# A change to a kernel

A Trainium2 kernel in raw Bass. Each change is traced through the code before it is run; then its result is given, and at the end why.

## The inputs

From the reference program:

~~~python
D_MODEL = 1024
BATCH = 1
SEQ = 1024
DEPTH = 2
N_META = 16
CONV_CH = 512
CONV_K = 31
ATT_HEADS = 8
HEAD_DIM = 64
ATT_WIDTH = ATT_HEADS * HEAD_DIM
IDX_HEADS = 8
IDX_DIM = 64
TOPK_MAX = 256
Q_BLOCK = 128
ROPE_THETA = 10000.0
AB_SPLIT_WIDTHS = (CONV_CH, CONV_CH, ATT_WIDTH, ATT_WIDTH, ATT_WIDTH, IDX_HEADS * IDX_DIM, IDX_DIM, IDX_HEADS)
RNN_WIDTH = 1280
RNN_BLOCKS = 10
RNN_BLOCK_W = RNN_WIDTH // RNN_BLOCKS
RNN_CONV_K = 4
RG_C = 8.0
N_GROUPS = 4
EXPERTS_PER_GROUP = 8
N_EXPERTS = N_GROUPS * EXPERTS_PER_GROUP
TOP_K_INNER = 2
D_EXPERT = 512
EXPERT_BLOCK = 128
LN_EPS = 1e-5
DN_ALPHA = (2 * DEPTH) ** 0.25
DN_BETA = (8 * DEPTH) ** -0.25
N_EVEN = (DEPTH + 1) // 2
N_ODD = DEPTH // 2
kernel_name = 'hybrid_conv_dsa_rglru_hmoe'
~~~

The reference program's inputs, by name, type and shape:

~~~text
x: float32 [1, 1024, 1024]
meta_tokens: float32 [16, 1024]
ab_w_in: float32 [1, 1024, 3144]
ab_conv_w: float32 [1, 31, 512]
ab_conv_b: float32 [1, 512]
ab_ln_g: float32 [1, 512]
ab_ln_b: float32 [1, 512]
ab_w_out: float32 [1, 1024, 1024]
c_w_in: float32 [1, 1024, 2560]
c_conv_w: float32 [1, 4, 1280]
c_conv_b: float32 [1, 1280]
c_gate_a_w: float32 [1, 10, 128, 128]
c_gate_a_b: float32 [1, 1280]
c_gate_x_w: float32 [1, 10, 128, 128]
c_gate_x_b: float32 [1, 1280]
c_lambda: float32 [1, 1280]
c_w_out: float32 [1, 1280, 1024]
moe_router_group_w: float32 [2, 1024, 4]
moe_router_group_b: float32 [2, 4]
moe_router_expert_w: float32 [2, 1024, 32]
moe_router_expert_b: float32 [2, 32]
moe_w_gate: float32 [2, 32, 1024, 512]
moe_w_up: float32 [2, 32, 1024, 512]
moe_w_down: float32 [2, 32, 512, 1024]
ln_mix_g: float32 [2, 1024]
ln_mix_b: float32 [2, 1024]
ln_ffn_g: float32 [2, 1024]
ln_ffn_b: float32 [2, 1024]
~~~

## The kernel

This version passes the check below. Parts that the changes do not touch are left out, as marked.

~~~python
from contextlib import ExitStack
import numpy as np
import concourse.bass as bass
from concourse import mybir
ALU = mybir.AluOpType
ACT = mybir.ActivationFunctionType
F32 = mybir.dt.float32
F32R = mybir.dt.float32r
I32 = mybir.dt.int32
U32 = mybir.dt.uint32
X = mybir.AxisListType.X
P = 128
D = 1024
KC = D // P
META = 16
SEQ = 1024
T = META + SEQ
TP = 1044
TC = TP // 3
NB = 1 + SEQ // P
CONV_CH, CONV_K = 512, 31
CT = CONV_CH // P
HEADS, HD = 8, 64
TOPK = 256
VW = HEADS * HD + HEADS
# ... lines 26 to 29 left out
FE = 512
# ... lines 31 to 82 left out
def load_constants(nc, const, const_d):
    with Ctx(nc) as c:
        loaded = c.sem("const_loaded")
        block = c.block()
        @block.sync
        def _(sp):
            sp.dma_start(const[:], const_d).then_inc(loaded, 16)
            sp.wait_ge(loaded, 16)
def load_and_split_h(nc, hT_d, hT_hi, hT_lo, cs, cos_d, sin_d, glu):
    with Ctx(nc) as c:
        raw = c.sb("hT_raw", [P, 2, TP])
        loaded = [c.sem(f"h_loaded{s}") for s in range(2)]
        hi_done, lo_done = c.sem("h_hi"), c.sem("h_lo")
        cs_loaded, glu_zeroed = c.sem("cs_loaded"), c.sem("glu_zeroed")
        block = c.block()
        @block.sync
        def _(sp):
            for k in range(KC):
                if k >= 2:
                    sp.wait_ge(lo_done, k - 1)
                sp.dma_start(raw[:, k % 2, :], hT_d[k]).then_inc(loaded[k % 2], 16)
            sp.dma_start(cs[:, 0, :], cos_d).then_inc(cs_loaded, 16)
            sp.dma_start(cs[:, 1, :], sin_d).then_inc(cs_loaded, 16)
            sp.wait_ge(cs_loaded, 32)
        @block.scalar
        def _(act):
            for k in range(KC):
                act.wait_ge(loaded[k % 2], 16 * (k // 2 + 1))
                act.activation(hT_hi[:, k, :], raw[:, k % 2, :], ACT.Copy).then_inc(hi_done, 1)
        @block.vector
        def _(dve):
            for k in range(KC):
                dve.wait_ge(hi_done, k + 1)
                dve.tensor_tensor(hT_lo[:, k, :], raw[:, k % 2, :], hT_hi[:, k, :].bitcast(F32),
                                  ALU.subtract).then_inc(lo_done, 1)
            dve.memset(glu[:, :, 0:CONV_K - 1], 0.0).then_inc(glu_zeroed, 1)
            dve.wait_ge(glu_zeroed, 1)
            dve.wait_ge(lo_done, KC)
STORE_INC = 4 * 16
def project_pairs(nc, name, hT_hi, hT_lo, w_d, pair0, loops, act_step, step, steps, store=None, extra=None,
                  on_pool=False, beside=None):
    with Ctx(nc) as c:
        raw = c.sb(name + "_w_raw", [P, 2, KC * P])
# ... lines 126 to 131 left out
        hi_done = [c.sem(name + f"_hi{s}") for s in range(2)]
        lo_done = [c.sem(name + f"_lo{s}") for s in range(2)]
# ... lines 134 to 139 left out
        block = c.block()
        @block.sync
        def _(sp):
            def load(p):
                for s in range(2):
                    sp.wait_ge(lo_done[s], p)
                    sp.dma_start(raw[:, s, :], w_d[bass.ds(p + pair0, 1), :, s, :].rearrange("a p n -> (a p) n")
# ... lines 147 to 150 left out
            for s in range(2):
                sp.dma_start(raw[:, s, :], w_d[pair0, :, s, :]).then_inc(w_loaded[s], 16)
# ... lines 153 to 166 left out
        def _(act):
            def split_hi(p, s):
                act.wait_ge(w_loaded[s], 16 * p + 16)
                if not (isinstance(p, int) and p == 0):
                    act.wait_ge(mm_done[s], p)
                act.activation(w_hi[:, s, :], raw[:, s, :], ACT.Copy).then_inc(hi_done[s], 1)
# ... lines 173 to 176 left out
            for s in range(2):
                act.sem_inc(taken[s], 1)
                split_hi(0, s)
            for kind, (a, b) in enumerate(loops):
                last = b == n_pairs
                with act.Fori(a, b - last) as p:
                    for s in range(2):
                        take(kind, p, s)
                        split_hi(p + 1, s)
            for s in range(2):
                take(len(loops) - 1, n_pairs - 1, s)
        def lows_and_steps(eng):
            def split_lo(p, s):
                eng.wait_ge(hi_done[s], p + 1)
                eng.tensor_tensor(w_lo[:, s, :], raw[:, s, :], w_hi[:, s, :].bitcast(F32), ALU.subtract
                                  ).then_inc(lo_done[s], 1)
# ... lines 193 to 201 left out
            for s in range(2):
                split_lo(0, s)
            base = 0
            for kind, (a, b) in enumerate(loops):
                last = b == n_pairs
                with eng.Fori(a, b - last) as p:
                    for s in range(2):
                        split_lo(p + 1, s)
# ... lines 210 to 214 left out
            def _(pool):
                lows_and_steps(pool)
            @block.vector
            def _(dve):
                beside(dve)
        else:
            @block.vector
            def _(dve):
                lows_and_steps(dve)
        @block.tensor
        def _(pe):
            with pe.Fori(0, n_pairs) as p:
                for s in range(2):
                    pe.wait_ge(lo_done[s], p + 1)
                    pe.wait_ge(taken[s], p + 1)
                    for j in range(3):
                        for k in range(KC):
                            a, m = slice(k * P, (k + 1) * P), slice(j * TC, (j + 1) * TC)
                            last = mm3(pe, ps[s][:, j, 0:TC], (w_hi[:, s, a], w_lo[:, s, a]),
                                       (hT_hi[:, k, m], hT_lo[:, k, m]), k == 0, k == KC - 1)
                    last.then_inc(mm_done[s], 1)
def rotary_pairs(nc, name, hT_hi, hT_lo, w_pairs_d, pair0, loops, cs, rot_d, rot0, glu=None, **kw):
# ... lines 237 to 243 left out
    def act_step(act, kind, stage, ps, s, p):
        fn = ACT.Sigmoid if kind != rot_kind and s == 0 else ACT.Copy
        return act.activation(stage[:, s, :].rearrange("p (j n) -> p j n", j=3), ps[:, :, 0:TC], fn)
    def step(eng, ch, kind, stage, t, p):
# ... lines 248 to 253 left out
        ch.link(eng.tensor_tensor(ro[:, 0, :], u[:, 0, :], u[:, 1, :], ALU.subtract))
# ... lines 255 to 258 left out
def project_v(nc, hT_hi, hT_lo, wv_d, v):
    half = VW // 2
    with Ctx(nc) as c:
        raw, hi, lo = c.sb("wv_raw", [P, 2, VW]), c.sb("wv_hi", [P, KC, VW], F32R), c.sb("wv_lo", [P, KC, VW], F32R)
        ps = [c.ps(f"v_ps{s}", [P, 2, 512]) for s in range(2)]
        loaded = [c.sem(f"wv_loaded{s}") for s in range(2)]
        hi_done, lo_done, mm_done, taken = c.sem("wv_hi_done"), c.sem("wv_lo_done"), c.sem("v_mm"), c.sem("v_taken")
        block = c.block()
        @block.sync
        def _(sp):
            for k in range(KC):
                if k >= 2:
                    sp.wait_ge(lo_done, k - 1)
                sp.dma_start(raw[:, k % 2, :], wv_d[k * P:(k + 1) * P, :]).then_inc(loaded[k % 2], 16)
        @block.vector
        def _(dve):
            for k in range(KC):
                dve.wait_ge(hi_done, k + 1)
                dve.tensor_tensor(lo[:, k, :], raw[:, k % 2, :], hi[:, k, :].bitcast(F32), ALU.subtract
                                  ).then_inc(lo_done, 1)
        @block.tensor
        def _(pe):
            for b in range(NB):
                if b >= 2:
                    pe.wait_ge(taken, b - 1)
                m, n = slice(tok0(b), tok0(b) + toks(b)), toks(b)
                for k in range(KC):
                    if b == 0:
                        pe.wait_ge(lo_done, k + 1)
                    for j in range(2):
                        a = slice(j * half, (j + 1) * half)
                        last = mm3(pe, ps[b % 2][0:n, j, 0:half], (hT_hi[:, k, m], hT_lo[:, k, m]),
                                   (hi[:, k, a], lo[:, k, a]), k == 0, k == KC - 1)
                last.then_inc(mm_done, 1)
        @block.scalar
        def _(act):
            for k in range(KC):
                act.wait_ge(loaded[k % 2], 16 * (k // 2 + 1))
                act.activation(hi[:, k, :], raw[:, k % 2, :], ACT.Copy).then_inc(hi_done, 1)
            for b in range(NB):
                n = toks(b)
                act.wait_ge(mm_done, b + 1)
                act.activation(v[0:n, b, :].rearrange("p (j n) -> p j n", j=2), ps[b % 2][0:n, :, 0:half],
                               ACT.Copy).then_inc(taken, 1)
            act.wait_ge(taken, NB)
WIDTH = [tok0(b) + toks(b) for b in range(NB)]
AT = [sum(WIDTH[:b]) for b in range(NB + 1)]
PICKED = [b for b in range(NB) if WIDTH[b] > TOPK]
# ... lines 307 to 311 left out
def index_scores(nc, const, rot_d, v, score):
    with Ctx(nc) as c:
        qi, ki_hi, ki_lo = c.sb("qi", [P, HEADS, TP], F32R), c.sb("ki_hi", [P, TP], F32R), c.sb("ki_lo", [P, TP], F32R)
        wi = c.sb("wi", [P, NB, HEADS])
        relu_out = c.sb("relu_out", [P, 2, TP])
        ps = [c.ps(f"ix_ps{s}", [P, 3 * 512]) for s in range(2)]
        k_loaded, hi_done, hi_copied, lo_done = (c.sem(n) for n in ("ki_loaded", "ix_hi", "ix_copied", "ix_lo"))
        q_loaded = [c.sem(f"qi_loaded{i}") for i in range(HEADS // 2)]
        mm_done, relu_done, add_done, chain = (c.sem(n) for n in ("ix_mm", "ix_relu", "ix_add", "ix_chain"))
        block = c.block()
        raw = ki_lo[:].bitcast(F32)
        @block.sync
        def _(sp):
            for p0 in (0, 64):
                sp.dma_start(raw[p0:p0 + 64, :], head_rows(rot_d, ROT_KI, (0, 1))[:, 0, :]).then_inc(k_loaded, 16)
            for h in range(0, HEADS, 2):
                for p0 in (0, 64):
                    sp.dma_start(qi[p0:p0 + 64, h:h + 2, :].bitcast(F32), head_rows(rot_d, ROT_QI, (h, 2))
                                 ).then_inc(q_loaded[h // 2], 16)
        @block.tensor
        def _(pe):
            pe.wait_ge(lo_done, HEADS + 1)
            pe.wait_ge(hi_copied, HEADS)
            for b in range(NB):
                for h in range(HEADS):
                    n = b * HEADS + h
                    if n >= 2:
                        pe.wait_ge(relu_done, n - 1)
                    for a, w in cut(WIDTH[b]):
                        o, q = ps[n % 2][0:toks(b), a:a + w], qi[:, h, tok0(b):tok0(b) + toks(b)]
                        pe.matmul(o, q, ki_hi[:, a:a + w], start=True, stop=False)
                        last = pe.matmul(o, q, ki_lo[:, a:a + w], start=False, stop=True)
                    last.then_inc(mm_done, 1)
        @block.scalar
        def _(act):
            act.wait_ge(k_loaded, 32)
            act.activation(ki_hi[:], raw[:], ACT.Copy).then_inc(hi_done, 1)
            for h in range(HEADS):
                act.wait_ge(q_loaded[h // 2], 32)
                if h >= 2:
                    act.wait_ge(lo_done, h)
                act.activation(relu_out[64:P, h % 2, :].bitcast(F32R), qi[64:P, h, :].bitcast(F32), ACT.Copy
                               ).then_inc(hi_done, 1)
            for b in range(NB):
                for h in range(HEADS):
                    n = b * HEADS + h
# ... lines 358 to 363 left out
        def _(dve):
            ch = Chain(dve, chain)
            dve.wait_ge(hi_done, 1)
            dve.tensor_tensor(ki_lo[:], raw[:], ki_hi[:].bitcast(F32), ALU.subtract).then_inc(lo_done, 1)
            for h in range(HEADS):
                dve.wait_ge(q_loaded[h // 2], 32)
                dve.tensor_copy(qi[0:64, h, :], qi[0:64, h, :].bitcast(F32)).then_inc(hi_copied, 1)
                dve.wait_ge(hi_done, h + 2)
                dve.tensor_tensor(qi[64:P, h, :], qi[64:P, h, :].bitcast(F32), relu_out[64:P, h % 2, :], ALU.subtract
                                  ).then_inc(lo_done, 1)
            for b in range(NB):
                n = toks(b)
                ins = dve.tensor_scalar(wi[0:n, b, :], v[0:n, b, HEADS * HD:VW], float(np.float32(HEADS ** -0.5)),
                                        HD ** -0.5, ALU.mult, ALU.mult)
            ch.link(ins)
            for b in range(NB):
                q, s = toks(b), score[0:toks(b), AT[b]:AT[b] + WIDTH[b]]
                for h in range(HEADS):
                    n = b * HEADS + h
# ... lines 383 to 389 left out
                dve.wait_ge(add_done, (b + 1) * HEADS)
                own = score[0:q, AT[b] + tok0(b):AT[b] + WIDTH[b]]
                ch.link(dve.tensor_tensor(own, own, const[0:q, C_CAUSAL:C_CAUSAL + q], ALU.add))
class Keys:
# ... lines 394 to 404 left out
    def find(self, ch, counted, bits, score, junk):
        dve, steps = ch.eng, 7
        k, c, keep = self.key[:, 0:NPICK], self.cand[:, 0:NPICK], self.keep[:, 0:NPICK]
        with dve.Fori(0, bits) as i:
# ... lines 409 to 411 left out
            for n, b in enumerate(PICKED):
# ... lines 413 to 424 left out
def conv_and_select(nc, const, cw, glu, score, keys, zero_slots):
    with Ctx(nc) as d:
# ... lines 427 to 433 left out
        block = d.block()
        @block.sync
        def _(sp):
            sp.wait_ge(zero_set, 1)
            zero_slots(sp, zeros).then_inc(slots_zeroed, 16)
            sp.wait_ge(slots_zeroed, 16)
        @block.tensor
        def _(pe):
            for t in range(CT):
                if t >= 2:
                    pe.wait_ge(conv_done, t - 1)
                for j in range(CONV_K):
                    n = t * CONV_K + j
                    pe.wait_ge(diag_done, n + 1)
                    for i in range(3):
                        last = pe.matmul(ps[t % 2][:, 512 * i:512 * i + TC], diag[:, n % DR, :],
                                         glu[:, t, j + i * TC:j + (i + 1) * TC], start=(j == 0), stop=(j == CONV_K - 1))
                    last.then_inc(conv_mm, 1)
        @block.gpsimd
        def _(pool):
            pool.memset(zeros[:], 0.0).then_inc(zero_set, 1)
            for n in range(CT * CONV_K):
                t, j = divmod(n, CONV_K)
                if n >= DR:
                    pool.wait_ge(conv_mm, n - DR + 1)
                pool.tensor_scalar(diag[:, n % DR, :], const[:, C_ID:C_ID + P], cw[:, t, j:j + 1], None, ALU.mult
                                   ).then_inc(diag_done, 1)
        @block.scalar
        def _(act):
            for t in range(CT):
                act.wait_ge(conv_mm, CONV_K * (t + 1))
                act.activation(glu[:, t, 0:TP].rearrange("p (i n) -> p i n", i=3),
                               ps[t % 2][:, :].rearrange("p (i n) -> p i n", i=3)[:, :, 0:TC], ACT.Identity,
                               bias=cw[:, t, CONV_K:CONV_K + 1]).then_inc(conv_done, 1)
            act.wait_ge(conv_done, CT)
        @block.vector
        def _(dve):
            ch = Chain(dve, chain)
            ch.link(dve.memset(one_row[:], 1.0))
            keys.find(ch, counted, KEY_BITS - EARLY_BITS, score, junk)
            keys.floats(ch.link, dve, keys.key[:, 0:NPICK])
            for b in range(NB):
                q, s = toks(b), score[0:toks(b), AT[b]:AT[b] + WIDTH[b]]
                if b in PICKED:
                    n = PICKED.index(b)
                    thr, nd = keys.flo[:, n:n + 1].bitcast(F32), keys.need[:, n:n + 1].bitcast(F32)
                    above = keys.cnt[:, n:n + 1].bitcast(F32)
                    gt, eq, cum = junk[:, 0:WIDTH[b]], junk2[:, 0:WIDTH[b]], cum_[:, 0:WIDTH[b]]
                    dve.tensor_scalar(eq, s, thr, None, ALU.is_equal)
                    ch.link(dve.tensor_scalar(gt, s, thr, 0.0, ALU.is_gt, ALU.add, accum_out=above))
                    dve.tensor_scalar(nd, above, -1.0, float(TOPK), ALU.mult, ALU.add)
                    ch.link(dve.tensor_tensor_scan(cum, one_row[:, 0:WIDTH[b]], eq, 0.0, ALU.mult, ALU.add))
                    ch.link(dve.scalar_tensor_tensor(eq, cum, nd, eq, ALU.is_le, ALU.mult))
                    ch.link(dve.tensor_tensor(gt, gt, eq, ALU.add))
                    ch.link(dve.tensor_scalar(s, gt, -1.0, -NEG, ALU.add, ALU.mult))
                else:
                    ch.link(dve.memset(s, 0.0))
                own = score[0:q, AT[b] + tok0(b):AT[b] + WIDTH[b]]
                ch.link(dve.tensor_tensor(own, own, const[0:q, C_CAUSAL:C_CAUSAL + q], ALU.add))
ORDER = (0, 8, 1, 7, 2, 6, 3, 5, 4)
def attention(nc, rot_d, const, v, score, oT):
    steps = [(h, b) for h in range(HEADS) for b in ORDER]
    N = len(steps)
    with Ctx(nc) as d:
        raw = d.sb("qk_raw", [P, 2, TP])
        qs, k_hi, k_lo = (d.sb(n, [P, 2, TP], F32R) for n in ("q_hi_lo", "k_hi", "k_lo"))
        sm, pr = d.sb("sm", [P, 2, T]), d.sb("pr", [P, 2, T])
        pT = d.sb("pT", [P, 2, NB * P])
        rdiag = d.sb("rdiag", [P, 2, P])
        mx, nmx, den, rden = (d.sb(n, [P, 2]) for n in ("mx", "nmx", "den", "rden"))
        s_ps, t_ps = d.ps("s_ps", [P, 3 * 512]), d.ps("t_ps", [P, 3 * 512])
        o_ps = d.ps("o_ps", [P, 2, 512])
        rsum, rcopied = d.sb("rsum", [P, 2, P]), d.sem("rcopied")
        loaded, hi_done, lo_done = d.sem("qk_loaded"), d.sem("qk_hi"), d.sem("qk_lo")
        s_mm, s_read, exp_done, t_mm, t_taken, pv_mm, o_done, mx_done, rden_done, rdiag_done = (
            d.sem(n) for n in ("s_mm", "s_read", "exp_done", "t_mm", "t_taken", "pv_mm", "o_done", "mx_done",
                               "rden_done", "rdiag_done"))
        block = d.block()
        @block.sync
        def _(sp):
            for h in range(HEADS):
                if h:
                    sp.wait_ge(lo_done, 2 * h)
                for j, row in enumerate((ROT_Q, ROT_K)):
# ... lines 518 to 523 stand in the diff
                h, b = steps[n]
                if n % NB == 0:
                    pe.wait_ge(lo_done, 2 * h + 2)
                if n:
                    pe.wait_ge(s_read, n)
                for a, w in cut(WIDTH[b]):
                    out, q = s_ps[0:toks(b), a:a + w], qs[:, h % 2, tok0(b):tok0(b) + toks(b)]
                    pe.matmul(out, q, k_hi[:, h % 2, a:a + w], start=True, stop=False)
                    last = pe.matmul(out, q, k_lo[:, h % 2, a:a + w], start=False, stop=True)
                last.then_inc(s_mm, 1)
            def turned(n):
                b = steps[n][1]
                q = toks(b)
                pe.wait_ge(exp_done, n + 1)
                if n:
                    pe.wait_ge(t_taken, n)
                for j in range(b + 1):
                    last = pe.transpose(t_ps[0:toks(j), j * P:j * P + q], pr[0:q, n % 2, tok0(j):tok0(j) + toks(j)],
                                        const[0:q, C_ID:C_ID + q])
                last.then_inc(t_mm, 1)
            scores(0)
            scores(1)
            turned(0)
            for n in range(N):
                h, b = steps[n]
                q = toks(b)
                if n + 2 < N:
                    scores(n + 2)
                if n + 1 < N:
                    turned(n + 1)
                pe.wait_ge(t_taken, n + 1)
                if n >= 2:
                    pe.wait_ge(o_done, n - 1)
                for j in range(b + 1):
                    pe.matmul(o_ps[:, n % 2, 0:q], v[0:toks(j), j, (h // 2) * P:(h // 2 + 1) * P],
                              pT[0:toks(j), n % 2, j * P:j * P + q], start=(j == 0), stop=(j == b))
                pe.wait_ge(rdiag_done, n + 1)
                pe.matmul(o_ps[:, n % 2, P:P + q], const[0:q, C_ONE:C_ONE + P], rdiag[0:q, n % 2, 0:q],
# ... lines 562 to 572 stand in the diff
                if n >= 2:
                    act.wait_ge(t_mm, n - 1)
# ... lines 575 to 582 stand in the diff
                h, b = steps[n]
                q = toks(b)
                act.wait_ge(t_mm, n + 1)
                if n >= 2:
                    act.wait_ge(pv_mm, n - 1)
                ins = act.activation(pT[0:META, n % 2, 0:q], t_ps[0:META, 0:q], ACT.Copy)
                if b:
                    ins = act.activation(pT[:, n % 2, P:(b + 1) * P], t_ps[:, P:(b + 1) * P], ACT.Copy)
# ... lines 591 to 598 stand in the diff
                h, b = steps[n]
                rows, q = slice((h % 2) * HD, (h % 2 + 1) * HD), toks(b)
                dve.wait_ge(pv_mm, n + 1)
                if n >= 2:
                    dve.wait_ge(o_done, n - 1)
                dve.tensor_copy(rsum[rows, n % 2, 0:q], o_ps[rows, n % 2, P:P + q]).then_inc(rcopied, 1)
# ... lines 605 to 616 stand in the diff
                dve.wait_ge(s_mm, n + 1)
                if n >= 2:
                    dve.wait_ge(exp_done, n - 1)
                i = slice(n % 2, n % 2 + 1)
                dve.tensor_tensor_reduce(sm[0:q, n % 2, 0:w], s_ps[0:q, 0:w], score[0:q, AT[b]:AT[b] + w], 1.0,
# ... lines 622 to 629 stand in the diff
                h, b = steps[n]
                q, i = toks(b), slice(n % 2, n % 2 + 1)
                if n + 2 < N:
                    biased(n + 2)
                dve.wait_ge(exp_done, n + 1)
                dve.reciprocal(rden[0:q, i], den[0:q, i]).then_inc(rden_done, 1)
                dve.wait_ge(rden_done, n + 1)
                if n >= 2:
                    dve.wait_ge(pv_mm, n - 1)
                dve.tensor_scalar(rdiag[0:q, n % 2, 0:q], const[0:q, C_ID:C_ID + q], rden[0:q, i], None, ALU.mult
# ... lines 640 to 647 stand in the diff
    parts = [(j * TC, min(TC, T - j * TC)) for j in range(3)]
    with Ctx(nc) as c:
        cen, sq = c.sb("cen", [P, CT, T]), c.sb("sq", [P, CT, T])
        std, rstd = c.sb("std", [P, T]), c.sb("rstd", [P, T])
        mu_ps, var_ps = c.ps("mu_ps", [P, 3, 512]), c.ps("var_ps", [P, 3, 512])
        mm, step, act_step, chain = c.sem("cn_mm"), c.sem("cn_dve"), c.sem("cn_act"), c.sem("cn_chain")
        var_done = c.sem("cn_var")
        block = c.block()
        @block.tensor
        def _(pe):
            for src, ps, need in ((conv, mu_ps, None), (sq, var_ps, CT)):
                if need:
                    pe.wait_ge(act_step, need)
                for j, (a, w) in enumerate(parts):
                    for t in range(CT):
                        last = pe.matmul(ps[:, j, 0:w], const[:, C_ONE:C_ONE + P], src[:, t, a:a + w],
                                         start=(t == 0), stop=(t == CT - 1))
                last.then_inc(mm, 1)
        @block.vector
        def _(dve):
            ch = Chain(dve, chain)
            dve.wait_ge(mm, 1)
            for j, (a, w) in enumerate(parts):
                ins = dve.tensor_scalar(std[:, a:a + w], mu_ps[:, j, 0:w], 1.0 / CONV_CH, None, ALU.mult)
            ch.link(ins)
            for t in range(CT):
                dve.tensor_tensor(cen[:, t, :], conv[:, t, 0:T], std[:, :], ALU.subtract).then_inc(step, 1)
            dve.wait_ge(mm, 2)
            dve.wait_ge(step, CT)
            for j, (a, w) in enumerate(parts):
                ins = dve.tensor_scalar(rstd[:, a:a + w], var_ps[:, j, 0:w], 1.0 / CONV_CH, EPS, ALU.mult, ALU.add)
            ch.link(ins)
            dve.sem_inc(var_done, 1)
            dve.wait_ge(act_step, CT + 1)
            ch.link(dve.reciprocal(rstd[:, :], std[:, :]))
            for t in range(CT):
                dve.tensor_tensor(conv[:, t, 0:T], cen[:, t, :], rstd[:, :], ALU.mult).then_inc(step, 1)
        @block.scalar
        def _(act):
            for t in range(CT):
                act.wait_ge(step, t + 1)
                act.activation(sq[:, t, :], cen[:, t, :], ACT.Square).then_inc(act_step, 1)
            for t in range(CT):
                if t == 0:
                    act.wait_ge(var_done, 1)
                    act.activation(std[:, :], rstd[:, :], ACT.Sqrt).then_inc(act_step, 1)
                act.wait_ge(step, CT + t + 1)
                act.activation(aT[:, t, 0:T], conv[:, t, 0:T], ACT.Silu, bias=lnp[:, CT + t:CT + t + 1],
                               scale=lnp[:, t:t + 1]).then_inc(act_step, 1)
            act.wait_ge(act_step, 2 * CT + 1)
LN_STEPS = 6
def layer_norm_rows(dve, ch, x, stat, gb, q, out, var_done, root_done, n):
    for j in range(2):
        ins = dve.bn_stats(stat[0:q, 6 * j:6 * j + 6], x[0:q, 512 * j:512 * j + 512])
# ... lines 702 to 706 left out
    ch.link(dve.tensor_scalar(x[0:q, :], x[0:q, :], stat[0:q, 12:13], stat[0:q, 14:15], ALU.subtract, ALU.mult))
# ... lines 708 to 712 left out
def mix_out(nc, name, const, srcs, w_d, resid_d, gb_d, wr_d, rb_d, h_d, logits, first):
    K = sum(n for _, n in srcs)
    src_tiles, k0 = [], 0
    for arr, n in srcs:
        src_tiles.append((arr, n, slice(k0, k0 + n)))
        k0 += n
    with Ctx(nc) as c:
        raw = c.sb(name + "_raw", [P, 2, D])
# ... lines 721 to 726 left out
        loaded = [c.sem(name + f"_wl{s}") for s in range(2)]
# ... lines 728 to 731 left out
        block = c.block()
        blocks, row0 = list(range(first, NB)), tok0(first)
        @block.sync
        def _(sp):
            for j in range(2):
                sp.dma_start(gb[:, j, :], gb_d[j:j + 1, :].broadcast_to([P, D])).then_inc(p_loaded, 16)
            sp.dma_start(wr[:], wr_d).then_inc(p_loaded, 16)
            sp.dma_start(rb[:], rb_d.broadcast_to([P, NG + NE])).then_inc(p_loaded, 16)
            for k in range(K):
                if k >= 2:
                    sp.wait_ge(w_lo_done, k - 1)
                sp.dma_start(raw[:, k % 2, :], w_d[k * P:(k + 1) * P, :]).then_inc(loaded[k % 2], 16)
            for n, b in enumerate(blocks):
                if n:
                    sp.wait_ge(res_used, n)
                sp.dma_start(res[0:toks(b), :], resid_d[tok0(b):tok0(b) + toks(b), :]).then_inc(r_loaded, 16)
        @block.gpsimd
        def _(pool):
            for n, b in enumerate(blocks):
                pool.wait_ge(normed, n + 1)
                pool.dma_start(h_d[tok0(b) - row0:tok0(b) - row0 + toks(b), :], h[0:toks(b), :]).then_inc(stored, 16)
            pool.wait_ge(stored, 16 * len(blocks))
        @block.scalar
        def _(act):
            def split(n):
# ... lines 757 to 759 left out
                for arr, m, ks in src_tiles:
                    ins = act.activation(x_hi[:, n % 2, ks, 0:toks(b)], arr[:, 0:m, tok0(b):tok0(b) + toks(b)], ACT.Copy)
                ins.then_inc(x_hi_done, 1)
            split(0)
            for k in range(K):
                act.wait_ge(loaded[k % 2], 16 * (k // 2 + 1))
                act.activation(w_hi[:, k, :], raw[:, k % 2, :], ACT.Copy).then_inc(w_hi_done, 1)
            split(1)
            for n, b in enumerate(blocks):
# ... lines 769 to 774 left out
                act.activation(hT[:, :, 0:toks(b)], t_ps[:].rearrange("p a (j n) -> p (a j) n", j=4)[:, :, 0:toks(b)],
                               ACT.Copy).then_inc(t_taken, 1)
        @block.vector
        def _(dve):
            def split(n):
                b = blocks[n]
                dve.wait_ge(x_hi_done, n + 1)
                for arr, m, ks in src_tiles:
                    ins = dve.tensor_tensor(x_lo[:, n % 2, ks, 0:toks(b)], arr[:, 0:m, tok0(b):tok0(b) + toks(b)],
                                            x_hi[:, n % 2, ks, 0:toks(b)].bitcast(F32), ALU.subtract)
                ins.then_inc(x_lo_done, 1)
            split(0)
            for k in range(K):
                dve.wait_ge(w_hi_done, k + 1)
                dve.tensor_tensor(w_lo[:, k, :], raw[:, k % 2, :], w_hi[:, k, :].bitcast(F32), ALU.subtract
# ... lines 790 to 796 left out
            for n, b in enumerate(blocks):
# ... lines 798 to 817 left out
        def _(pe):
            def product(n):
# ... lines 820 to 823 left out
                for k in range(K):
                    if n == 0:
                        pe.wait_ge(w_lo_done, k + 1)
                    for j in range(2):
                        a = slice(512 * j, 512 * j + 512)
# ... lines 829 to 841 left out
            for n, b in enumerate(blocks):
# ... lines 843 to 855 left out
def route(nc, name, const, logits, tok_ids, gates, dest, meta_i, idx, table_d, first):
    nb = NB - first
    B = slice(first, NB)
    with Ctx(nc) as c:
        def t3(n, w):
            return c.sb(name + n, [P, NB, w])
# ... lines 862 to 864 left out
        both, rank, tot = t3("_bo", NE), t3("_rk", NE), t3("_to", NE)
        m1, m2, gs, tmp, idf = (c.sb(name + n, [P, NB, 1]) for n in ("_m1", "_m2", "_gs", "_tm", "_id"))
# ... lines 867 to 874 left out
        block = c.block()
# ... lines 876 to 878 left out
        def _(dve):
# ... lines 880 to 896 left out
            link(dve.tensor_tensor(g_e[:, B, :], logits[:, B, 0:NG], bc(m1, NG), ALU.subtract))
# ... lines 898 to 902 left out
            for g in range(NG):
                s = slice(g * EPG, (g + 1) * EPG)
# ... lines 905 to 910 left out
            link(dve.tensor_tensor(tmp[:, B, :], m2[:, B, :], m1[:, B, :], ALU.subtract))
# ... lines 912 to 918 left out
            if first == 0:
                link(dve.tensor_scalar(both[:, 0, :], both[:, 0, :], tok_ids[:, 2 * NB:2 * NB + 1].bitcast(F32), None, ALU.mult))
# ... lines 921 to 925 left out
            for b in range(first, NB):
# ... lines 927 to 933 left out
            link(dve.tensor_tensor(pst[:], pend[:], nblk[:], ALU.subtract))
# ... lines 935 to 948 left out
        def _(act):
            act.wait_ge(routed, 1)
            act.activation(g_c[:, B, :], g_e[:, B, :], ACT.Exp).then_inc(act_sem, 1)
            act.wait_ge(routed, 2)
            act.activation(tmp[:, B, :], tmp[:, B, :], ACT.Exp).then_inc(act_sem, 1)
        @block.tensor
        def _(pe):
            pe.wait_ge(routed, 3)
            src = both[:, B, :].rearrange("p b e -> p (b e)")
            pe.matmul(ps[0][:, 0:nb * NE], const[:, C_TRI:C_TRI + P], src, start=True, stop=True)
            pe.matmul(ps[1][:, 0:nb * NE], const[:, C_ONE:C_ONE + P], src, start=True, stop=True).then_inc(mm, 1)
        @block.gpsimd
        def _(pool):
# ... lines 962 to 966 left out
            for b in range(first, NB):
                for j in range(2):
                    q = toks(b)
                    pool.indirect_dma_start(table_d, bass.IndirectOffsetOnAxis(dest[0:q, b, j:j + 1].bitcast(U32), 0),
                                            tok_ids[0:q, (NB if first else 0) + b:(NB if first else 0) + b + 1], None).then_inc(scat, 16)
# ... lines 972 to 976 left out
def experts(nc, name, const, h_d, y_d, idx, meta_i, wg_d, wu_d, wd_d):
    CH = 2048
    NCH = 6
    with Ctx(nc) as c:
        raw = c.sb(name + "raw", [P, NCH, CH])
# ... lines 982 to 991 left out
        hi_done = [c.sem(name + f"_hi{i}") for i in range(NCH)]
        lo_done = [c.sem(name + f"_lo{i}") for i in range(NCH)]
# ... lines 994 to 998 left out
        block = c.block()
# ... lines 1000 to 1007 left out
        def _(sp):
            n = count(sp)
            with sp.Fori(0, n) as g:
                e = sp.value_load(meta_i[0:1, bass.ds(g + 1, 1)], min_val=0, max_val=NE - 1)
                for i in range(NCH):
                    sp.wait_ge(lo_done[i], g + 1)
                    rows = KC * P // 2 if i < 4 else FE // 2
                    w, at = ((wg_d, wu_d, wd_d)[i // 2], (i % 2) * (4 if i < 4 else 2))
                    src = w[bass.ds(e, 1), :, :].rearrange("a (p c) n -> (a p) c n", p=P)[:, at:at + (4 if i < 4 else 2), :]
                    sp.dma_start(raw[:, i, :].rearrange("p (c n) -> p c n", c=4 if i < 4 else 2), src).then_inc(landed[i], 16)
        @block.gpsimd
        def _(pool):
            with pool.Fori(0, count(pool)) as g:
                pool.wait_ge(x_tr, g + 1)
                pool.tensor_copy(ix[:], idx[:, bass.ds(g, 1)]).then_inc(ix_done, 1)
                pool.wait_ge(ix_done, g + 1)
                pool.sem_inc(ix_taken, 1)
                pool.indirect_dma_start(x[:], None, h_d, bass.IndirectOffsetOnAxis(ix[:, 0:1].bitcast(U32), 0)
                                        ).then_inc(x_in, 16)
        @block.scalar
        def _(act):
            def split_w(i, g, first=False):
# ... lines 1030 to 1032 left out
                act.activation(w_hi[:, i, :], raw[:, i, :], ACT.Copy).then_inc(hi_done[i], 1)
            def split_x(g):
                act.wait_ge(x_tr, g + 2)
                act.activation(x_hi[:].rearrange("p k n -> p (k n)"), xt_ps[:].rearrange("p a n -> p (a n)"), ACT.Copy
                               ).then_inc(x_hi_done, 1)
            def turn(g, last):
# ... lines 1039 to 1046 left out
                act.activation(h_hi[:].rearrange("p k n -> p (k n)"), ht_ps[:], ACT.Copy).then_inc(h_hi_done, 1)
# ... lines 1048 to 1053 left out
                act.activation(y[:], y_ps[:].rearrange("p a n -> p (a n)"), ACT.Copy).then_inc(y_taken, 1)
# ... lines 1055 to 1067 left out
        def _(dve):
            def split_w(i, g):
                dve.wait_ge(hi_done[i], g + 1)
                dve.tensor_tensor(w_lo[:, i, :], raw[:, i, :], w_hi[:, i, :].bitcast(F32), ALU.subtract
                                  ).then_inc(lo_done[i], 1)
            def split_x(g):
                dve.wait_ge(x_hi_done, g + 1)
                dve.tensor_tensor(x_lo[:].rearrange("p k n -> p (k n)"), xt_ps[:].rearrange("p a n -> p (a n)"),
                                  x_hi[:].rearrange("p k n -> p (k n)").bitcast(F32), ALU.subtract).then_inc(x_lo_done, 1)
            def turn(g, last):
# ... lines 1078 to 1087 left out
                dve.tensor_tensor(h_lo[:].rearrange("p k n -> p (k n)"), ht_ps[:],
                                  h_hi[:].rearrange("p k n -> p (k n)").bitcast(F32), ALU.subtract).then_inc(h_lo_done, 1)
# ... lines 1090 to 1093 left out
            for i in range(NCH):
                dve.sem_inc(lo_done[i], 1)
# ... lines 1096 to 1100 left out
        def _(pe):
# ... lines 1102 to 1107 left out
            def turn(g, is_last):
                pe.wait_ge(x_lo_done, g + 1)
                for m, ps in ((0, g_ps), (1, u_ps)):
                    for k in range(KC):
                        i = 2 * m + k // 4
                        if k % 4 == 0:
                            pe.wait_ge(lo_done[i], g + 2)
                        a = slice((k % 4) * FE, (k % 4 + 1) * FE)
# ... lines 1116 to 1127 left out
                for i in (4, 5):
                    pe.wait_ge(lo_done[i], g + 2)
                    steps = [(k, j, slice((k % 2) * D + j * 512, (k % 2) * D + j * 512 + 512))
# ... lines 1131 to 1142 left out
def combine(nc, name, const, gates, dest, y_d, h_d, gb_d, out_d, hT_hi, hT_lo, first, out0):
    STEPS = 3 + LN_STEPS - 1
    blocks = list(range(first, NB))
    with Ctx(nc) as c:
# ... lines 1147 to 1157 left out
        block = c.block()
        @block.gpsimd
        def _(pool):
            for n, b in enumerate(blocks):
                if n >= 2:
                    pool.wait_ge(normed, n - 1)
                for j in range(2):
                    pool.indirect_dma_start(y[j][0:toks(b), n % 2, :], None, y_d,
                                            bass.IndirectOffsetOnAxis(dest[0:toks(b), b, j:j + 1].bitcast(U32), 0)
                                            ).then_inc(y_l[n % 2], 16)
# ... lines 1168 to 1172 left out
        def _(sp):
            for j in range(2):
                sp.dma_start(gb[:, j, :], gb_d[j:j + 1, :].broadcast_to([P, D])).then_inc(p_l, 16)
            for n, b in enumerate(blocks):
                if n >= 2:
                    sp.wait_ge(normed, n - 1)
                sp.dma_start(r[0:toks(b), n % 2, :], h_d[tok0(b) - out0:tok0(b) - out0 + toks(b), :]).then_inc(r_l[n % 2], 16)
                if n:
                    store(sp, n - 1)
            store(sp, len(blocks) - 1)
            for s in range(2):
                sp.wait_ge(st[s], 16 * len(blocks[s::2]))
        def tv(n, q):
            return t_ps[n % 2][:].rearrange("p a (j n) -> p (a j) n", j=4)[:, :, 0:q]
        def lo(dve, n):
            b, q = blocks[n], toks(blocks[n])
            dve.wait_ge(hi_d, n + 1)
            m = slice(tok0(b), tok0(b) + q)
            dve.tensor_tensor(hT_lo[:, :, m], tv(n, q), hT_hi[:, :, m].bitcast(F32), ALU.subtract).then_inc(lo_d, 1)
        @block.vector
        def _(dve):
            dve.wait_ge(p_l, 32)
            for n, b in enumerate(blocks):
# ... lines 1196 to 1210 left out
                if hT_hi is not None and n:
                    lo(dve, n - 1)
            if hT_hi is not None:
                lo(dve, len(blocks) - 1)
                dve.wait_ge(lo_d, len(blocks))
        @block.scalar
        def _(act):
            for n, b in enumerate(blocks):
                q = toks(b)
                layer_norm_root(act, stat, q, var_done, root_done, n + 1)
                if hT_hi is not None:
                    act.wait_ge(t_mm, n + 1)
                    act.activation(hT_hi[:, :, tok0(b):tok0(b) + q], tv(n, q), ACT.Copy).then_inc(hi_d, 1)
        if hT_hi is not None:
            @block.tensor
            def _(pe):
                for n, b in enumerate(blocks):
                    q = toks(b)
                    pe.wait_ge(normed, n + 1)
                    if n >= 2:
                        pe.wait_ge(lo_d, n - 1)
                    for k in range(KC):
                        last = pe.transpose(t_ps[n % 2][:, k // 4, (k % 4) * P:(k % 4) * P + q], o[0:q, n % 2, k * P:(k + 1) * P],
                                            const[0:q, C_ID:C_ID + q])
                    last.then_inc(t_mm, 1)
def project_odd(nc, hT_hi, hT_lo, w_pairs_d, xr, gate):
    def act_step(act, kind, stage, ps, s, p):
        fn = ACT.Gelu_apprx_tanh if s == 0 else ACT.Copy
# ... lines 1239 to 1243 left out
def recurrence(nc, xr, gate, wab_d, rp, yg):
    B_A, B_X, LAM, CB, CW = 0, RT, 2 * RT, 3 * RT, 4 * RT
    with Ctx(nc) as c:
# ... lines 1247 to 1254 left out
        block = c.block()
        @block.sync
        def _(sy):
            sy.dma_start(w[:], wab_d).then_inc(w_l, 16)
            sy.wait_ge(w_l, 16)
        @block.scalar
        def _(act):
# ... lines 1262 to 1269 left out
            for t in range(RT):
# ... lines 1271 to 1274 left out
                for j, (dst, col) in enumerate(((rr, B_A), (ii, B_X))):
# ... lines 1276 to 1323 left out
        def _(pe):
            pe.wait_ge(w_l, 16)
            for t in range(RT):
                pe.wait_ge(conv_d, t + 1)
                if t:
                    pe.wait_ge(sig_d, 2 * t)
                for j in range(2):
                    for a0, n in cut(T):
                        last = pe.matmul(ps[j][:, a0:a0 + n], w[:, j * RT + t, :], xc[:, t % 2, a0:a0 + n], start=True, stop=True)
                last.then_inc(mm, 1)
def trunk(nc, A, out):
# ... lines 1335 to 1338 left out
    with Ctx(nc) as g:
        const = g.sb("const", [P, C_ALL])
        tok_ids = g.sb("tok_ids", [P, 2 * NB + 1], I32)
        cw, lnp, rp = g.sb("cw", [P, CT, CONV_K + 1]), g.sb("lnp", [P, 2 * CT]), g.sb("rp", [P, 8 * RT])
        logits = g.sb("logits", [P, NB, NG + NE])
        gates, dest = g.sb("gates", [P, NB, 2]), g.sb("dest", [P, NB, 2], I32)
# ... lines 1345 to 1353 left out
            def _(sp):
                for dst, src in ((const, "const"), (tok_ids, "tok_ids"), (cw, "conv_wb"), (lnp, "conv_ln"), (rp, "rg_params")):
                    sp.dma_start(dst[:], A[src]).then_inc(ld, 16)
                sp.wait_ge(ld, 80)
            @block.vector
            def _(dve):
                dve.memset(logits[:], 0.0).then_inc(z, 1)
                dve.wait_ge(z, 1)
        with Ctx(nc) as c:
            glu, v = c.sb("glu", [P, CT, CONV_K - 1 + TP]), c.sb("v", [P, NB, VW])
# ... lines 1364 to 1399 left out
                        def _(dve):
                            dve.memset(hT_hi[:, :, T:TP].bitcast(F32), 0.0).then_inc(z, 1)
                            dve.memset(hT_lo[:, :, T:TP].bitcast(F32), 0.0).then_inc(z, 1)
                            dve.wait_ge(z, 2)
# ... lines 1404 to 1411 left out
def lay_out(i):
# ... lines 1413 to 1422 left out
    def rotary(m):
        m4 = m.reshape(D, HEADS, 2, 32)
# ... lines 1425 to 1442 left out
    tok = np.zeros((P, 2 * NB + 1), np.int32)
    for b in range(NB):
        tok[:, b] = np.minimum(tok0(b) + r, T - 1)
        tok[:, NB + b] = np.maximum(tok0(b) + r - META, 0)
    tok[:, 2 * NB] = (r < META).astype(np.float32).view(np.int32)
# ... lines 1448 to 1475 left out
~~~

## The check

Each version is built for the chip and then run in the instruction-level simulator with its race detector on. The run must end, and the outputs must be finite and agree with the reference within bounds. A version can fail by a data race, a semaphore race, a deadlock, NaN or inf, wrong values, a read of memory that it has not written, or a refusal by the build. The simulator fills memory that was never written with NaN and refuses most reads of bytes that still belong to an earlier tile.

## Change 1, to the kernel above

~~~diff
--- before.py
+++ after.py
@@ -518,6 +518,18 @@
                     for p0 in (0, 64):
                         sp.dma_start(raw[p0:p0 + 64, j, :], head_rows(rot_d, row, (h, 1))[:, 0, :]).then_inc(loaded, 16)
             sp.wait_ge(loaded, 64 * HEADS)
+        @block.gpsimd
+        def _(pool):
+            for h in range(HEADS):
+                pool.wait_ge(loaded, 64 * (h + 1))
+                if h >= 2:
+                    pool.wait_ge(s_mm, (h - 1) * NB)
+                s = h % 2
+                for j, (hi, lo, rows) in enumerate(((qs, qs, slice(64, P)), (k_hi, k_lo, slice(0, P)))):
+                    pool.tensor_scalar(hi[:, s, :], raw[:, j, :], 1.0, None, ALU.mult).then_inc(hi_done, 1)
+                    pool.wait_ge(hi_done, 2 * h + j + 1)
+                    pool.tensor_tensor(lo[rows, s, :], raw[rows, j, :], hi[rows, s, :].bitcast(F32), ALU.subtract
+                                       ).then_inc(lo_done, 1)
         @block.tensor
         def _(pe):
             def scores(n):
@@ -562,11 +574,6 @@
                           start=True, stop=True).then_inc(pv_mm, 1)
         @block.scalar
         def _(act):
-            def split_hi(h, j):
-                act.wait_ge(loaded, 64 * (h + 1))
-                if h >= 2:
-                    act.wait_ge(s_mm, (h - 1) * NB)
-                act.activation((qs, k_hi)[j][:, h % 2, :], raw[:, j, :], ACT.Copy).then_inc(hi_done, 1)
             def exps(n):
                 q, w = toks(steps[n][1]), WIDTH[steps[n][1]]
                 act.wait_ge(mx_done, n + 1)
@@ -575,8 +582,6 @@
                     act.wait_ge(rden_done, n - 1)
                 act.activation(pr[0:q, n % 2, 0:w], sm[0:q, n % 2, 0:w], ACT.Exp, bias=nmx[0:q, n % 2:n % 2 + 1],
                                scale=HD ** -0.5, accum_out=den[0:q, n % 2:n % 2 + 1]).then_inc(exp_done, 1)
-            for j in range(2):
-                split_hi(0, j)
             exps(0)
             exps(1)
             for n in range(N):
@@ -591,8 +596,6 @@
                 ins.then_inc(t_taken, 1)
                 if n + 2 < N:
                     exps(n + 2)
-                if h + 1 < HEADS and n % NB in (4, 5):
-                    split_hi(h + 1, n % NB - 4)
         @block.vector
         def _(dve):
             def take_out(n):
@@ -605,12 +608,6 @@
                 dve.wait_ge(rcopied, n + 1)
                 dve.tensor_tensor(oT[rows, h // 2, tok0(b):tok0(b) + q], o_ps[rows, n % 2, 0:q], rsum[rows, n % 2, 0:q],
                                   ALU.mult).then_inc(o_done, 1)
-            def split_lo(h, j):
-                dve.wait_ge(hi_done, 2 * h + j + 1)
-                s, rows = h % 2, (slice(64, P), slice(0, P))[j]
-                hi, lo = ((qs, qs), (k_hi, k_lo))[j]
-                dve.tensor_tensor(lo[rows, s, :], raw[rows, j, :], hi[rows, s, :].bitcast(F32), ALU.subtract
-                                  ).then_inc(lo_done, 1)
             def biased(n):
                 b = steps[n][1]
                 q, w = toks(b), WIDTH[b]
@@ -622,8 +619,6 @@
                                          -3.0e38, ALU.add, ALU.max, mx[0:q, i]).then_inc(s_read, 1)
                 dve.wait_ge(s_read, n + 1)
                 dve.tensor_scalar(nmx[0:q, i], mx[0:q, i], -HD ** -0.5, None, ALU.mult).then_inc(mx_done, 1)
-            for j in range(2):
-                split_lo(0, j)
             biased(0)
             biased(1)
             for n in range(N):
@@ -640,8 +635,6 @@
                                   ).then_inc(rdiag_done, 1)
                 if n:
                     take_out(n - 1)
-                if h + 1 < HEADS and n % NB in (4, 5):
-                    split_lo(h + 1, n % NB - 4)
             take_out(N - 1)
             dve.wait_ge(o_done, N)
 def conv_norm(nc, const, conv, lnp, aT):
~~~

### Trace

1. The hunks.
- Hunk 1: adds a `@block.gpsimd` body to `attention`. Per head it writes `qs`, `k_hi`, `k_lo` slot `h % 2`, reads `raw`, waits on `loaded`, `s_mm`, `hi_done`, and increments `hi_done`, `lo_done`.
- Hunk 2: removes ScalarE's `split_hi` (waits on `loaded` and `s_mm`; increments `hi_done`).
- Hunks 3 and 4: remove its calls, for head 0 and at `n % NB in (4, 5)`.
- Hunk 5: removes VectorE's `split_lo` (wait on `hi_done`; increments `lo_done`).
- Hunks 6 and 7: remove its calls.

2. Are the operands legal on GpSimd? `raw`, `qs`, `k_hi` and `k_lo` all come from `d.sb`, so none is in PSUM. `pool.tensor_scalar(..., 1.0, None, ALU.mult)` has the form of the printed `pool.tensor_scalar(diag..., None, ALU.mult)`, with an immediate in place of a pointer. `lows_and_steps(pool)` contains a `tensor_tensor` subtract into `w_lo`, whose declaration is left out. On float32r outputs from GpSimd compute instructions the Trainium skill does not say. No printed line refuses it, but a refusal by the builder stays an open risk that reading cannot settle. Both inputs of each subtract use the same `rows`, so they start at the same partition (64 or 0).

3. Counts, with NB = 9, HEADS = 8, N = 72. Each head gives two `hi_done` and two `lo_done` increments.
- h=0: waits `loaded >= 64`; j=0 waits `hi_done >= 1`, j=1 waits `>= 2`; `lo_done` ends at 2.
- h=1: `loaded >= 128`; `hi_done` 3 and 4; `lo_done` 4.
- h=4: `loaded >= 320`, `s_mm >= 27`; `hi_done` 9 and 10.
- h=7: `loaded >= 512`, `s_mm >= 54`; `hi_done` 15 and 16; `lo_done` 16.
TensorE's `pe.wait_ge(lo_done, 2 * h + 2)` needs 2 at h=0 and 16 at h=7. The sync wait `2 * h` needs 14 at h=7. Every value is reached exactly.

4. Can `loaded >= 64 * (h + 1)` be met by a mix of heads? Each head issues 2 rows × 2 halves × 16 = 64. Head h+1's DMAs are issued only after `sp.wait_ge(lo_done, 2 * (h + 1))`, and those increments come from Pool after its own wait on `64 * (h + 1)`. At most one head's four DMAs are in flight, and Pool waits for their full total.

5. Can the next load overwrite `raw` while Pool still reads it? Head h−1 has four readers of `raw`: two `tensor_scalar`, two `tensor_tensor`. `lo_done >= 2h` needs both subtracts complete. Each subtract was issued after the `hi_done` wait for its own `tensor_scalar`. So all four reads precede the DMA, through `sp.wait_ge(lo_done, 2 * h)`.

6. Pool against Pool. The Trainium skill, "GPSIMD Engine Reference", warns that consecutive Pool instructions are no barrier between cores. For j=0 the subtract reads and overwrites `qs[64:P, s]`, which the `tensor_scalar` before it wrote. `pool.wait_ge(hi_done, 2 * h + j + 1)` stands between them, and the increment is attached to the producer. For j=1 the same wait covers `k_hi` before `k_lo` is formed. The j=0 subtract and the j=1 `tensor_scalar` have no wait between them. The first touches `qs` and `raw[:, 0]`, the second `k_hi` and `raw[:, 1]`, which are disjoint.

7. Are the values of `hi_done` and `lo_done` ambiguous? Each `hi_done` increment is waited on before the next is issued. The two `lo_done` increments of one head have no direct wait between them, but both waiters (TensorE at `2h+2`, sync at `2h`) wait for even values. Head h+1's increments need the load that sync issues after `lo_done >= 2h+2`. TensorE's wait for `2h+2` can therefore only be met by the increments of heads 0 to h.

8. Can slot `h % 2` be overwritten while TensorE reads head h−2? The only printed readers of `qs`, `k_hi`, `k_lo` are the matmuls in `scores(n)`. Head h−2 covers n = 9(h−2) to 9(h−1)−1, and its last step brings `s_mm` to 9(h−1). For h=2 that is 9, for h=7 it is 54, matching `pool.wait_ge(s_mm, (h - 1) * NB)`. The increment sits on `last`. The Trainium skill, "PSUM — Partial Sum Buffer", states that matmuls start and complete in program order, so earlier matmuls are done too. Slot 1 at h=1 has no earlier reader. The write after write on the slot, head h over head h−2, is ordered through `lo_done` → TensorE → `s_mm` → Pool.

9. Who writes before the first read? `scores(0)` waits `lo_done >= 2`. By then `qs[:, 0]` is written on all 128 partitions and all TP columns by the `tensor_scalar`, rows 64 to 127 replaced by the remainder; `k_hi[:, 0]` and `k_lo[:, 0]` are fully written. `raw` is filled in halves at `p0` 0 and 64. For later heads the wait sits at `n % NB == 0`, the first step of the head.

10. Deadlock? Pool at head h needs `s_mm >= 9(h−1)`, given by `scores(9(h−1)−1)`, which needs only `lo_done >= 2(h−2)+2`, already produced. It needs `loaded`, which needs `lo_done >= 2h`, its own earlier output. TensorE stalling at `scores(9h)` waits on Pool head h, whose needs all lie earlier in TensorE's order. ScalarE and VectorE no longer feed the split. No cycle forms.

11. Waits that left with the removed blocks. ScalarE lost `loaded` and `s_mm`; VectorE lost `hi_done`. The remaining ScalarE work touches `sm`, `pr`, `nmx`, `den`, `pT`, `t_ps`, under `mx_done`, `t_mm`, `rden_done`, `pv_mm`. VectorE's `biased(0)` waits `s_mm >= 1` before reading `s_ps`. None of it touches `raw`, `qs`, `k_hi` or `k_lo`. Two lines of `exps` between the hunks, where its waits sit, are as printed and unchanged.

12. End of block. Pool has no final wait. Its last increment, `lo_done` = 16, is waited on by TensorE at n=63, and VectorE ends on `dve.wait_ge(o_done, N)`, downstream of it.

13. Values. Multiplying by 1.0 is exact in fp32. If the write into float32r rounds, `hi + lo` rebuilds `raw` as before. If it does not round, `hi` equals `raw` and `lo` is 0. The row layout (q high part on 0 to 63, low part on 64 to 127) is unchanged. The shared SBUF port with VectorE blocks one side for an instruction, which costs time only.

14. Weighing. No race, cycle or unwritten read follows from the printed lines. The riskiest new access is Pool's overwrite of `qs[:, s]` and `k_hi[:, s]` for head h, now running ahead as early as it can; `pool.wait_ge(s_mm, (h - 1) * NB)` closes it. The remaining risk is a build refusal of a float32r output on GpSimd's `tensor_scalar` (step 2), which nothing printed establishes. The forecast is a pass.

Verdict before the run: it passes the check (chance of passing: 85 in 100).

### Result

The version failed with a data race.

~~~text
RaceCondition: Serialization hazard (Pool instruction with Q7 core 0 reading SBUF partitions 64-79 then Pool instruction with Q7 core 4 reading SBUF partitions 64-79): the earlier instruction is Pool instruction #165 and engine Pool is only synchronized with Pool instructions through #164 when the current instruction issues; two Q7 cores both reading, or both writing, the same 16 SBUF partitions at the same time can corrupt data and hang the Pool engine (seen on trn2 hardware). Make the Pool engine wait for the earlier instruction's completion before it issues the current one.
Earlier instruction:
I-3442 :  PL TensorTensor wait:S[qk_hi]>=1 out=[dt.float32r@q_hi_lo_set+133632:[[2088, 64], [1, 1044]]] in=[dt.float32@qk_raw_set+133632:[[2088, 64], [1, 1044]], dt.float32@q_hi_lo_set+133632:[[2088, 64], [1, 1044]]] op=AluOpType.subtract  update:S[qk_lo]++1
Current instruction:
I-3443 :  PL TensorScalarPtr out=[dt.float32r@k_hi_set:[[2088, 128], [1, 1044]]] in=[dt.float32@qk_raw_set+1044:[[2088, 128], [1, 1044]], 1] op0=AluOpType.mult reverse0=False op1=AluOpType.bypass reverse1=False apply_transpose=False is_tensor_scalar_addr=False is_scalar_tensor_tensor=False is_tensor_tensor_scan=False negate_second_output=False  update:S[qk_hi]++1
~~~

## Trying a fix

The message names two Pool instructions of one head. The earlier, #165, is the j=0 subtract on `rows` = `slice(64, P)`: its operands start at partition 64, so Q7 core 0 takes 64-79. The current one is the j=1 `tensor_scalar` into `k_hi`, on 128 partitions from 0, so core 4 takes 64-79. `pool.wait_ge(hi_done, 2 * h + j + 1)` covers only #164, the `tensor_scalar` into `qs`. Nothing waits for the subtract's `lo_done` increment, so both cores can read those 16 partitions together. The added j loop sets this off; step 6 compared bytes only. A repair must make Pool wait for each subtract before its next instruction. Waiting inside the loop, after the subtract, keeps the rows and the split on Pool. The other printed Pool compute instructions start at partition 0.

~~~diff
--- before.py
+++ after.py
@@ -531,4 +531,5 @@
                     pool.tensor_tensor(lo[rows, s, :], raw[rows, j, :], hi[rows, s, :].bitcast(F32), ALU.subtract
                                        ).then_inc(lo_done, 1)
+                    pool.wait_ge(lo_done, 2 * h + j + 1)
         @block.tensor
         def _(pe):
~~~

The new wait needs `lo_done` 1 and 2 at h=0 and 15 and 16 at h=7, each supplied by the subtract just issued, so it cannot deadlock. Both changes of partition start, 0 to 64 and 64 to 0, now have a completion wait between them. No increment is added, so the waits at `2 * h` and `2 * h + 2` keep their counts. What remains is a value risk: whether Pool's float32r outputs are rounded as ScalarE's were. A pass is expected. Chance of passing: 89 in 100.

The patched version passed the check.

The pass confirms that the added wait cures the fault; it was not run on a chip. "Nothing waits for the subtract's `lo_done` increment" is false: sync and TensorE wait for it, but Pool did not before its next instruction. "A repair must make Pool wait for each subtract" is too wide: the j=1 wait adds nothing, since the next head's `loaded` wait already implies it. The patch gives up the overlap of the j=0 subtract with the `k_hi` write.

## Why change 1 failed

The deciding rule comes from the message: two Q7 cores must not both read, or both write, the same 16 partitions at once, whichever columns they touch. Cores are counted from the operand's start partition. Before the change this work ran on ScalarE and VectorE, with no Q7 core involved. On trn2 the overlap has been seen to corrupt data and hang the engine; whether the cores meet depends on timing. This version was not run on a chip.

The trace in hindsight. Step 6 reached the exact pair and dismissed it: "The first touches `qs` and `raw[:, 0]`, the second `k_hi` and `raw[:, 1]`, which are disjoint." It assumed that disjoint bytes make two Pool instructions safe to overlap, although it had just cited that they are no barrier between cores. Step 2 noted the start "64 or 0" and never asked which core serves those partitions. Step 7 saw the missing wait on `lo_done` again and tested only the counts.

Step 14's "No race, cycle or unwritten read follows from the printed lines" is false as to the race, and the step named the wrong access as riskiest. The float32r refusal feared in steps 2 and 14 did not occur, and the patched version's pass shows that the values hold too. Step 8's "only printed readers" leaves out Pool's own subtracts, which read `qs` and `k_hi`; this hides no hazard, because TensorE waits on their `lo_done` before the matmuls that raise `s_mm`. Step 10's "which needs only" leaves out `pe.wait_ge(s_read, n)` and the other waits that stand earlier in TensorE's program; they lead to ScalarE and VectorE work on earlier steps, which needs nothing from Pool's later heads, so no cycle is hidden. The counts in steps 3, 4 and 8 recount correctly.

To carry over. When work moves onto GpSimd, compare the partition ranges of each Pool compute instruction's operands, inputs with inputs and outputs with outputs, with those of the Pool compute instructions that can follow before it completes. Where two such ranges overlap but start at different partitions, look for a wait on the earlier instruction's completion even if the bytes are disjoint or only read.
